# A change to a kernel

A Trainium2 kernel in raw Bass. Each change is traced through the code before it is run; then its result is given, and at the end why.

## The inputs

From the reference program:

~~~python
D_MODEL = 1024
BATCH = 1
SEQ = 1024
DEPTH = 1
DEC_BATCH = 1
DEC_SEQ = 32
PAST_LEN = 128
CHUNK = 64
PLE_DIM = 256
MIX_WIDTH = D_MODEL
CONV_CH = MIX_WIDTH // 2
POOL_CH = MIX_WIDTH - CONV_CH
CONV_K = 31
POOL_WINDOWS = (2, 4, 8, 16)
N_POOL_GROUPS = len(POOL_WINDOWS)
POOL_GROUP = POOL_CH // N_POOL_GROUPS
POOL_HIST = max(POOL_WINDOWS) - 1
IN_COLS = 2 * CONV_CH + POOL_CH
N_EXPERT_GROUPS = 4
EXPERTS_PER_GROUP = 8
N_EXPERTS = N_EXPERT_GROUPS * EXPERTS_PER_GROUP
TOP_K = 2
D_EXPERT = D_MODEL // 2
DISPATCH_BLOCK = 128
EPS = 1e-6
kernel_name = "hybrid_conv_pool_hmoe_stream_step"
~~~

The reference program's inputs, by name, type and shape:

~~~text
x_prompt: float32 [1, 1024, 1024]
x_sample: float32 [1, 32, 1024]
state_conv: float32 [1, 1, 30, 512]
state_pool: float32 [1, 1, 15, 512]
p_prompt: float32 [1, 1, 1024, 256]
p_sample: float32 [1, 1, 32, 256]
g_mix: float32 [1, 1024]
w_in: float32 [1, 1024, 1536]
w_dw: float32 [1, 31, 512]
b_dw: float32 [1, 512]
g_conv_ln: float32 [1, 512]
b_conv_ln: float32 [1, 512]
w_pw: float32 [1, 512, 512]
b_pw: float32 [1, 512]
w_pool: float32 [1, 4, 128, 128]
pool_scale: float32 [1, 512]
w_out: float32 [1, 1024, 1024]
g_ffn: float32 [1, 1024]
w_route_group: float32 [1, 1024, 4]
b_route_group: float32 [1, 4]
w_route_expert: float32 [1, 1024, 32]
b_route_expert: float32 [1, 32]
w_exp_gate: float32 [1, 32, 1024, 512]
w_exp_up: float32 [1, 32, 1024, 512]
w_exp_down: float32 [1, 32, 512, 1024]
g_ple: float32 [1, 1024]
w_ple_gate: float32 [1, 1024, 1024]
b_ple_gate: float32 [1, 1024]
w_ple_proj: float32 [1, 256, 1024]
g_final: float32 [1024]
~~~

## The kernel

This version passes the check below. Parts that the changes do not touch are left out, as marked.

~~~python
from contextlib import ExitStack
import concourse.bass as bass
from concourse import mybir
F32, F32R = mybir.dt.float32, mybir.dt.float32r
BF16, I32 = mybir.dt.bfloat16, mybir.dt.int32
ACT, ALU, AX = mybir.ActivationFunctionType, mybir.AluOpType, mybir.AxisListType
P = 128
D, SEQ, DEC, CH = 1024, 1024, 32, 512
PLE, TAPS, POOL_HIST, POOL_GROUPS = 256, 31, 15, 4
CONV_HIST = TAPS - 1
GROUPS, PER_GROUP, D_EXP = 4, 8, 512
EXPERTS = GROUPS * PER_GROUP
EPS = 1e-6
KD = D // P
KE = D_EXP // P
KC = CH // P
GAP = 32
SAMPLE = SEQ + GAP
TILES = (SAMPLE + DEC + P - 1) // P
ROWS = TILES * P
COLS = SAMPLE + DEC
CHUNKS = 3
CHUNK_AT = (0, 384, 640, COLS)
assert GAP >= CONV_HIST
P_BDW, P_GLN, P_BLN, P_BPW, P_SCALE = TAPS, TAPS + 1, TAPS + 2, TAPS + 3, TAPS + 4
P_CHIST = TAPS + 5
P_PHIST = P_CHIST + CONV_HIST
P_ALL = P_PHIST + POOL_HIST
BLOCK, SIDES = 64, P // 64
MAX_BLOCKS = (SEQ + DEC + BLOCK - 1) // BLOCK
MAX_EXTRA = 2 * (SEQ + DEC) // BLOCK
ITEMS = EXPERTS + MAX_EXTRA
PIECE = 2048
SLOTS = 3
# ... lines 35 to 41 stand in the diff
    return pe.matmul(out, x_lo, w_hi, start=False, stop=stop)
GU, DOWN = (0, 1, 2, 3), (4, 5)
PIECES = GU + DOWN
LANDED = (32, 32, 32, 32, 16, 16)
def piece_from(eng, S, s, dst, e, loaded):
    if s in GU:
        rows = slice(2 * P * s, 2 * P * s + 2 * P)
        for m in range(2):
            eng.dma_start(dst.rearrange("p (k m n) -> p k m n", k=2, m=2)[:, :, m, :],
                          S.w_experts[m][0, e, rows, :].rearrange("o (k p) n -> p (o k) n", p=P)).then_inc(loaded, 16)
    else:
        first = 2 * P * (s - DOWN[0])
        eng.dma_start(dst.rearrange("p (k n) -> p k n", k=2),
                      S.w_experts[2][0, e, first:first + 2 * P, :].rearrange("o (k p) n -> p (o k) n", p=P))\
           .then_inc(loaded, 16)
def load_piece(eng, S, s, n, slot, e):
    if type(n) is not int or n >= 2:
        eng.wait_ge(S.raw_loaded[s], (n - 1) * LANDED[s])
    if type(n) is not int:
        eng.sem_inc(S.waits_met, 1)
    if type(n) is not int or n >= 3:
        eng.wait_ge(S.w_ready[s], n - 1)
    if type(n) is not int:
        eng.sem_inc(S.waits_met, 1)
    piece_from(eng, S, s, S.raw[:, slot, s, :], e, S.raw_loaded[s])
def copy_piece(eng, S, n, s, items):
    eng.wait_ge(S.raw_loaded[s], n * LANDED[s])
    eng.wait_ge(S.w_used[s], items)
    raw = S.raw[:, bass.ds((n + 1) % 2, 1), s, :]
    copy = eng.copy if s in (0, 2, 4) else eng.tensor_copy
    copy(S.work[s][:, :], raw).then_inc(S.w_ready[s], 1)
# ... lines 73 to 89 left out
def late_project(pe, S, t, ps):
    pe.wait_ge(S.proj_w_loaded, 32)
    for h in range(2):
        for k in range(PLE // P):
            half = slice(h * 512, (h + 1) * 512)
            last = pe.matmul(ps[:, half], S.p_late[:, t - LATE, k, :], S.late_w[:, k, half], start=(k == 0), stop=(k == PLE // P - 1))
    last.then_inc(S.late_projected, 1)
def late_leave(act, S, t, ps):
    act.wait_ge(S.late_projected, t - LATE + 1)
    act.activation(S.late_rows[t - LATE], ps, ACT.Copy).then_inc(S.late_left, 1)
# ... lines 100 to 105 left out
BATCHES = tuple((t,) for t in range(TILES))
# ... lines 107 to 124 left out
def front(nc, S, i):
# ... lines 126 to 131 left out
    rows_of = [min(P, COLS - t * P) for t in range(TILES)]
    half = lambda h: slice(h * HALF, (h + 1) * HALF)
    with ExitStack() as ctx:
# ... lines 135 to 138 left out
        ss, ms, rstd = sb("ss1", [P, TILES]), sb("ms1", [P, TILES]), sb("rstd1", [P, TILES])
        ss2, ms2, rstd2 = sb("ss4", [P, TILES]), sb("ms4", [P, TILES]), sb("rstd4", [P, TILES])
        S.rstd_ffn = rstd2
        ln_var, ln_rstd = sb("conv_var", [P, TILES]), sb("conv_rstd", [P, TILES])
        w_route = sb("w_route", [P, KD, GROUPS + EXPERTS])
        with ExitStack() as over:
            S.p_rows, S.proj_w = sb("p_rows", [P, TILES, PLE], F32, over), sb("ple_proj", [P, PLE // P, D], F32, over)
# ... lines 146 to 183 left out
        bank = [ctx.enter_context(nc.psum_tensor(f"bank{b}", [P, 512], F32)) for b in range(5)]
# ... lines 185 to 212 left out
        S.x2_stored, S.h2_stored = x2_stored, h2_stored
        last_ready, last_turned, last_left = sem("last_rows_ready"), sem("last_rows_turned"), sem("last_rows_left")
        taps_of = [(c, slice(0, SPLIT)) for c in range(KC)] + [(c, slice(SPLIT, COLS)) for c in range(KC)]
        with nc.Block(no_gpsimd_drain=True) as block:
            @block.sync
            def _(sp):
                def load_x(t):
# ... lines 220 to 223 left out
                    if t < TILES - 1:
# ... lines 225 to 246 left out
                for t in range(DEEP, TILES):
# ... lines 248 to 250 left out
                sp.wait_ge(turned, 2 * TILES)
# ... lines 252 to 265 left out
                sp.wait_ge(norm_ready, TILES)
# ... lines 267 to 283 left out
                def load_x2(t):
# ... lines 285 to 287 left out
                    if t < TILES - 1:
# ... lines 289 to 297 left out
                def load_projection():
                    sp.wait_ge(conv_done, 2 * KC)
                    sp.wait_ge(tail_read, 2 * KC)
                    sp.dma_start(S.p_rows[:, 0:TILES - 1, :], i["p_prompt"][0, 0].rearrange("(t p) n -> p t n", p=P))\
# ... lines 302 to 304 left out
                    sp.dma_start(S.p_rows[GAP:GAP + DEC, TILES - 1, :], i["p_sample"][0, 0]).then_inc(S.sample_loaded, 16)
# ... lines 306 to 308 left out
                for t in range(TILES):
# ... lines 310 to 313 left out
                    if t + 3 < TILES:
                        load_x2(t + 3)
                    if t == TILES - 2:
# ... lines 317 to 320 left out
                for j in range(2):
                    sp.wait_ge(x2_stored[j], 16 * ((TILES + 2 - j) // 3))
                sp.wait_ge(h2_stored[1], 16 * (TILES // 2))
            @block.gpsimd
            def _(pool):
# ... lines 326 to 394 left out
                pool.memset(S.p_rows[:, TILES - 1, :], 0.0).then_inc(S.p_cleared, 1)
# ... lines 396 to 404 left out
                pool.wait_ge(x2_stored[0], 16 * (TILES // 3))
                pool.wait_ge(h2_ready, TILES - 2)
# ... lines 407 to 740 left out
            def _(dve):
# ... lines 742 to 863 left out
                def last_gain(h):
                    dve.wait_ge(added, 2 * TILES - 1 + h)
                    if h == 0:
                        dve.wait_ge(var_sum, PARTED)
                    dve.tensor_tensor(last_rows[:, half(h)], x2[(TILES - 1) % 3][:, half(h)], gain2[:, half(h)], ALU.mult)\
# ... lines 869 to 1106 left out
            def _(pe):
# ... lines 1108 to 1119 left out
                def z_products(c, s, n):
# ... lines 1121 to 1123 left out
                    if c == 0 and s == "g":
                        pe.wait_ge(lo_ready, (6, 10, 2 * TILES)[n])
# ... lines 1126 to 1259 left out
                def last_turn(j):
# ... lines 1261 to 1263 left out
                    else:
                        pe.wait_ge(scaled, PARTED)
                        pe.wait_ge(var_ready, TILES)
# ... lines 1267 to 1270 left out
                def last_route(j):
                    pe.wait_ge(last_left, j + 1)
                    for k in range(j * KH, (j + 1) * KH):
                        last = pe.matmul(S.ps_route[:, TILES - 1, :], last_t[:, k, :], w_route[:, k, :],
# ... lines 1275 to 1359 left out
def tables(sb):
    T, E = TILES, EXPERTS
# ... lines 1362 to 1369 left out
    t.tri, t.ones = sb("earlier", [P, P], BF16), sb("ones_b", [P, P], BF16)
# ... lines 1371 to 1373 left out
def routing_tables(pool, S):
    T, E, t, made = TILES, EXPERTS, S.tables, S.tables_made
# ... lines 1376 to 1416 left out
def routing(nc, S):
    T, E, G, C8 = TILES, EXPERTS, GROUPS, PER_GROUP
    with ExitStack() as ctx:
# ... lines 1420 to 1452 left out
        KP = PLE // P
# ... lines 1454 to 1463 left out
        with nc.Block(no_gpsimd_drain=True) as block:
            @block.sync
            def _(sp):
# ... lines 1467 to 1469 left out
                for s in PIECES:
                    piece_from(sp, S, s, S.work[s], slice(0, 1), S.first_loaded[s // DOWN[0]])
# ... lines 1472 to 1474 left out
                for t in range(LATE):
# ... lines 1476 to 1481 left out
                gather_tokens(pool, S, 0)
            @block.scalar
            def _(act):
                def leave_p(t):
                    act.wait_ge(p_turned, t + 1)
                    if 2 <= t < LATE:
                        act.wait_ge(projected, 2 * t - 2)
                    out = p_t[t % 2][:, :, :] if t < LATE else S.p_late[:, t - LATE, :, :]
                    act.activation(out, ps_pt[t % 2][:, :, :], ACT.Copy).then_inc(p_left, 1)
                def leave_proj(t, halves=(0, 1)):
                    if t >= SLOTS:
                        act.wait_ge(proj_stored[t % SLOTS], t // SLOTS * 16)
                    for h in halves:
                        half = slice(h * 512, (h + 1) * 512)
                        act.wait_ge(projected, 2 * t + h + 1)
                        act.activation(proj_out[t % SLOTS][:, half], ps_proj[:, half], ACT.Copy).then_inc(proj_left, 1)
                leave_p(0)
                leave_p(1)
                leave_proj(0)
                leave_p(2)
                leave_proj(1, (0,))
                act.wait_ge(to_exp, 1)
                act.activation(g4[:, :, :], g4[:, :, :], ACT.Exp).then_inc(exp_ready, 1)
                act.activation(m2[:, :], m2[:, :], ACT.Exp).then_inc(exp_ready, 1)
                leave_proj(1, (1,))
                leave_p(3)
                leave_proj(2)
# ... lines 1509 to 1518 stand in the diff
                    if t < T - 1:
                        pe.wait_ge(p_loaded, 16)
                    else:
                        pe.wait_ge(sample_loaded, 16)
                    if t >= 2:
                        pe.wait_ge(p_left, t - 1)
                    for k in range(KP):
                        last = pe.transpose(ps_pt[t % 2][:, k, :], p_rows[:, t, k * P:(k + 1) * P], S.ident[:, :])
                    last.then_inc(p_turned, 1)
                def project(t, h, ks=range(KP)):
                    if ks[0] == 0:
                        pe.wait_ge(p_left, t + 1)
                        if t > 0:
                            pe.wait_ge(proj_left, 2 * t + h - 1)
                    for k in ks:
                        half = slice(h * 512, (h + 1) * 512)
                        last = pe.matmul(ps_proj[:, half], p_t[t % 2][:, k, :], proj_w[:, k, half],
                                         start=(k == 0), stop=(k == KP - 1))
                    if k == KP - 1:
                        last.then_inc(projected, 1)
                def count_tokens():
                    for t in range(T):
                        pe.matmul(ps_count_col, ohs[:, :, t], tab.ones[:, 0:1], start=(t == 0), stop=(t == T - 1))
                    for t in range(T):
                        last = pe.matmul(ps_count_row, tab.ones[:, 0:E], ohs[:, :, t], start=(t == 0), stop=(t == T - 1))
                    last.then_inc(ranked, 1)
                def rank_tokens():
# ... lines 1546 to 1556 left out
                turn_p(0)
                turn_p(1)
                pe.wait_ge(proj_w_loaded, 16)
                project(0, 0)
                project(0, 1)
                turn_p(2)
                project(1, 0)
                pe.wait_ge(to_rank, 1)
                count_tokens()
                rank_tokens()
                project(1, 1, (0,))
                pe.wait_ge(to_rank, 2)
                pe.matmul(ps_order, S.ones[0:E, 0:E], order_diag[0:E, :], start=True, stop=True).then_inc(ranked, 1)
                pe.wait_ge(to_rank, 3)
                pe.matmul(ps_rank[:, :, :], block_rows[0:E, :], tab.sums[0:E, 0:E].unsqueeze(1).to_broadcast([E, T, E]),
                          start=False, stop=True).then_inc(ranked, 1)
                pe.wait_ge(to_rank, 4)
                pe.matmul(ps_ends, block_rows[0:E, :], tab.sums[0:E, E:], start=True, stop=True).then_inc(ranked, 1)
                pe.matmul(ps_expert, tab.expert_row[0:E, :], at_order[0:E, :], start=True, stop=True).then_inc(ranked, 1)
                project(1, 1, (1,))
                turn_p(3)
                project(2, 0)
                project(2, 1)
                pe.wait_ge(to_place, 1)
                list_tokens(0)
                pe.wait_ge(to_place, 2)
                list_tokens(1).then_inc(placed, 1)
                turn_p(4)
                project(3, 0)
                pe.wait_ge(to_place, 3)
# ... lines 1587 to 1597 stand in the diff
                def step(ins):
                    links[0] += 1
                    ins.then_inc(chain, 1)
                    dve.wait_ge(chain, links[0])
                tt = lambda o, a, b, op: step(dve.tensor_tensor(o, a, b, op))
                ts = lambda o, a, s1, s2, o1, o2=None: step(
                    dve.tensor_scalar(o, a, s1, s2, o1) if o2 is None else dve.tensor_scalar(o, a, s1, s2, o1, o2))
                stt = lambda o, a, s, b, o1, o2: step(dve.scalar_tensor_tensor(o, a, s, b, o1, o2))
                red = lambda o, a, op: step(dve.tensor_reduce(o, a, AX.X, op))
                def argfirst(out, values, best, n, work):
                    tt(work, values, bc(best.unsqueeze(2), [P, T, n]), ALU.is_equal)
                    tt(work, bc(tab.idx_off[:, 0:n].unsqueeze(1), [P, T, n]), work, ALU.mult)
                    red(out, work, ALU.min)
                tt(lg[:, 0:T - 1, :], S.ps_route[:, 0:T - 1, :], bc(bias[:, :].unsqueeze(1), [P, T - 1, G + E]), ALU.add)
                stt(lg[:, T - 1, :], S.ps_route[:, T - 1, :], S.rstd_ffn[:, T - 1:T], bias[:, :], ALU.mult, ALU.add)
                red(best[:, :], lg[:, :, 0:G], ALU.max)
                argfirst(gsel[:, :], lg[:, :, 0:G], best[:, :], G, g4[:, :, :])
                tt(g4b[:, :, :], bc(tab.idx_off[:, 0:G].unsqueeze(1), [P, T, G]), bc(gsel[:, :].unsqueeze(2), [P, T, G]), ALU.is_equal)
                tt(e32[:, :, :, :], lg[:, :, G:].rearrange("p t (g e) -> p t g e", g=G),
                   bc(g4b[:, :, :].unsqueeze(3), [P, T, G, C8]), ALU.mult)
                red(esel[:, :, :], e32[:, :, :, :].rearrange("p t g e -> p t e g"), ALU.add)
                red(m1[:, :], esel[:, :, :], ALU.max)
                argfirst(eid[:, 0, :], esel[:, :, :], m1[:, :], C8, e8[:, :, :])
                tt(e8[:, :, :], bc(tab.idx_off[:, 0:C8].unsqueeze(1), [P, T, C8]), bc(eid[:, 0, :].unsqueeze(2), [P, T, C8]),
                   ALU.is_equal)
                stt(e8b[:, :, :], e8[:, :, :], -1e30, esel[:, :, :], ALU.mult, ALU.add)
                red(m2[:, :], e8b[:, :, :], ALU.max)
                argfirst(eid[:, 1, :], e8b[:, :, :], m2[:, :], C8, e8[:, :, :])
# ... lines 1626 to 1677 left out
                ts(tokens_low[:, :], ps_items[:, :], tab.own_side[:, :], None, ALU.add)
                step(dve.tensor_copy(S.item_tokens[:, :], tokens_low[:, :]))
                dve.sem_inc(S.tokens_ready, 1)
                step(dve.tensor_copy(S.last_item[:, :], n1[:, :]))
                tt(out_rows[:, :], slot[:, :], kept[:, :, :].rearrange("p k t -> p (k t)"), ALU.add)
                step(dve.tensor_copy(S.out_row[:, :, :].rearrange("p k t -> p (k t)"), out_rows[:, :]))
                dve.wait_ge(ranked, 5)
                step(dve.tensor_copy(S.expert_at[:, :], ps_expert))
                dve.wait_ge(placed, 2)
                step(dve.tensor_copy(S.item_expert[:, :], flat_tot[:, 0:ITEMS + 1]))
                dve.wait_ge(exp_ready, 2)
                red(gw[:, :], g4[:, :, :], ALU.add)
                step(dve.reciprocal(gw[:, :], gw[:, :]))
                ts(best[:, :], m2[:, :], 1.0, None, ALU.add)
                step(dve.reciprocal(best[:, :], best[:, :]))
                tt(S.gate[:, 0, :], best[:, :], gw[:, :], ALU.mult)
                tt(S.gate[:, 1, :], S.gate[:, 0, :], m2[:, :], ALU.mult)
def experts(nc, S, ple_gate, ple_proj, gains):
    with ExitStack() as ctx:
        sb = lambda n, s, d=F32: ctx.enter_context(nc.sbuf_tensor(n, s, d))
        sem = lambda n: S.stack.enter_context(nc.semaphore(n))
        work, w_ready, w_used = S.work, S.w_ready, S.w_used
        x = S.x_tokens
        x_t = sb("x_turned", [P, KD // SIDES, P])
        act_g, hid = sb("act_gate", [P, D_EXP // SIDES]), sb("hidden", [P, D_EXP // SIDES])
        h_t = sb("h_turned", [P, KE // SIDES, P])
        y, y_end = sb("y_tile", [P, D // SIDES]), sb("y_tile_end", [P, D // SIDES])
        psum = lambda n, s: ctx.enter_context(nc.psum_tensor(n, s, F32))
# ... lines 1706 to 1712 stand in the diff
        y_left, y_stored = sem("y_left"), sem("y_stored")
        final_of = lambda eng: eng.value_load(S.last_item[0:1, 0:1], min_val=EXPERTS - 1, max_val=ITEMS - 1)
        expert_of = lambda eng, i: eng.value_load(S.item_expert[0:1, bass.ds(i, 1)], min_val=0, max_val=EXPERTS - 1)
        side = [slice(j * BLOCK, (j + 1) * BLOCK) for j in range(SIDES)]
        share = lambda width, j: slice(j * width // SIDES, (j + 1) * width // SIDES)
        with nc.Block(no_gpsimd_drain=True) as block:
            @block.sync
            def _(sp):
                for s in (0, 1, 2):
                    load_piece(sp, S, s, 2, 1, slice(2, 3))
                sp.dma_start(S.late_w[:, :, :], ple_proj).then_inc(S.proj_w_loaded, 16)
                def load_set(n, slot):
                    e = sp.value_load(S.expert_at[0:1, bass.ds(n, 1) if type(n) is not int else slice(n, n + 1)],
                                      min_val=0, max_val=EXPERTS - 1)
                    for s in PIECES:
                        load_piece(sp, S, s, n, slot, bass.ds(e, 1))
                half = FIXED + (EXPERTS - FIXED) // 4 * 2
                with sp.Fori(FIXED, half, 2) as n:
                    for odd in range(2):
                        load_set(n + odd, odd)
                for rows, src, loaded in zip((S.g_ple_rows, S.b_ple_rows, S.g_final_rows), gains,
                                             (S.g_ple_loaded, S.ple_rows_loaded, S.ple_rows_loaded)):
                    sp.dma_start(rows[:, :], src.partition_broadcast(P)).then_inc(loaded, 16)
                with sp.Fori(half, EXPERTS - 1, 2) as n:
                    for odd in range(2):
                        load_set(n + odd, odd)
                load_set(EXPERTS - 1, 0)
                for s in range(4):
# ... lines 1741 to 1746 left out
                for j in range(SLOTS):
                    sp.wait_ge(S.proj_stored[j], 16 * len(range(j, LATE, SLOTS)))
                sp.wait_ge(S.x2_stored[2], 16 * (TILES // 3))
# ... lines 1750 to 1766 left out
            def _(act):
# ... lines 1768 to 1785 left out
                def iteration(i, first=False, final=False):
                    e = 0 if first else expert_of(act, i)
                    if not final:
                        take(expert_of(act, i + 1), e, GU[0::2], i + 1)
                    act.wait_ge(w_used[GU[3]], i + 1)
                    act.activation(act_g[:, :], ps_gu[:, 0, :], ACT.Silu).then_inc(silu_ready, 1)
                    if not final:
                        leave_x(i + 1)
                    if not first:
                        take(e, expert_of(act, i - 1), DOWN[0:1], i)
                        leave_y(i - 1)
                        if not final:
                            store_y(i - 1)
                    act.wait_ge(hid_turned, i + 1)
                    act.activation(h_t[:, :, :], ps_h[:, :, :], ACT.Copy).then_inc(ht_ready, 1)
                    if final:
                        store_y(i - 1)
                def gate_hi(s):
                    act.wait_ge(S.raw_loaded[s], LANDED[s] * (EXPERTS - 1) + 16)
                    act.wait_ge(w_ready[s], EXPERTS)
                    act.activation(S.ple_hi[s][:, :], S.raw[:, 1, s, :], ACT.Copy).then_inc(S.ple_hi_ready, 1)
                act.sem_inc(y_left, 1)
                act.sem_inc(y_stored, 16 * SIDES)
                leave_x(0)
                iteration(0, first=True)
                with act.Fori(1, end) as i:
                    iteration(i)
                iteration(end, final=True)
                leave_y(end, y_end)
                store_y(end, y_end)
                gate_hi(2)
# ... lines 1817 to 1822 stand in the diff
                def take(now, before, slots, items):
                    with dve.If(now != before):
                        for s in slots:
                            copy_piece(dve, S, now, s, items)
                def iteration(i, first=False, final=False):
                    e = 0 if first else expert_of(dve, i)
                    if not final:
                        later = expert_of(dve, i + 1)
                        take(later, e, GU[1:2], i + 1)
                    dve.wait_ge(silu_ready, i + 1)
                    dve.tensor_tensor(hid[:, :], ps_gu[:, 1, :], act_g[:, :], ALU.mult).then_inc(hid_ready, 1)
                    if not final:
                        take(later, e, GU[3:4], i + 1)
                    if not first:
                        take(e, expert_of(dve, i - 1), DOWN[1:2], i)
                iteration(0, first=True)
                with dve.Fori(1, end) as i:
                    iteration(i)
                iteration(end, final=True)
                for j in range(SLOTS):
                    dve.wait_ge(S.proj_stored[j], 16 * len(range(j, LATE, SLOTS)))
                for n, s in enumerate((0, 1)):
                    dve.wait_ge(S.raw_loaded[s], LANDED[s] * (EXPERTS - 1) + 16)
                    dve.wait_ge(w_ready[s], EXPERTS)
                    dve.tensor_copy(S.ple_hi[s][:, :], S.raw[:, 1, s, :]).then_inc(S.ple_split, 1)
                    dve.wait_ge(S.ple_split, 2 * n + 1)
                    dve.wait_ge(w_ready[DOWN[s]], EXPERTS)
                    gate_lo(dve, S, s)
# ... lines 1851 to 1854 left out
            def _(pe):
# ... lines 1856 to 1861 left out
                def gate_up(i, e, first=False):
# ... lines 1863 to 1867 left out
                    for s in GU:
# ... lines 1869 to 1872 left out
                        for k in (2 * s, 2 * s + 1):
                            w = work[s].rearrange("p (k m n) -> p k m n", k=2, m=2)[:, k % 2, :, :]
# ... lines 1875 to 1879 left out
                def down(i, e):
                    pe.wait_ge(ht_ready, i + 1)
                    pe.wait_ge(y_left, i + 1)
                    for s in DOWN:
                        pe.wait_ge(w_ready[s], e + 1)
                        for k in range(2 * (s - DOWN[0]), 2 * (s - DOWN[0]) + 2):
                            w = work[s].rearrange("p (k n) -> p k n", k=2)[:, k % 2, :]
                            of, c = divmod(k, KE // SIDES)
                            for j in range(SIDES):
                                last = pe.matmul(ps_y[side[j], :], h_t[:, c, side[of]], w[:, share(D, j)],
                                                 start=(k == 0), stop=(k == KE - 1))
                        last.then_inc(w_used[s], 1)
                def turn_hid(i):
                    pe.wait_ge(hid_ready, i + 1)
                    for k in range(KE // SIDES):
                        last = pe.transpose(ps_h[:, k, :], hid[:, k * P:(k + 1) * P], S.ident[:, :])
                    last.then_inc(hid_turned, 1)
                turn_x(0)
                gate_up(0, 0, first=True)
                turn_x(1)
                turn_hid(0)
                pe.wait_ge(S.first_loaded[1], sum(LANDED[s] for s in DOWN))
                for s in DOWN:
                    pe.sem_inc(w_ready[s], 1)
                with pe.Fori(1, end) as i:
                    gate_up(i, expert_of(pe, i))
                    turn_x(i + 1)
                    down(i - 1, expert_of(pe, i - 1))
                    turn_hid(i)
                gate_up(end, EXPERTS - 1)
                down(end - 1, expert_of(pe, end - 1))
                turn_hid(end)
                down(end, EXPERTS - 1)
                late_project(pe, S, LATE, ps_late[1])
# ... lines 1914 to 1919 stand in the diff
    whole = [slice(0, D)]
    cols_in = lambda t: halves if t == 0 else whole
    cols_out = lambda t: halves if t == LAST else whole
    n_in = lambda t, j=0: j + 1 if t == 0 else t + 2
    n_out = lambda t, j=0: t + 1 + j
    done_in = lambda t: n_in(t, len(cols_in(t)) - 1)
    done_out = lambda t: n_out(t, len(cols_out(t)) - 1)
    with ExitStack() as ctx:
        sb = lambda n, s, d=F32: ctx.enter_context(nc.sbuf_tensor(n, s, d))
        sem = lambda n: S.stack.enter_context(nc.semaphore(n))
        room = S.room
        x2, y1, y2, x3, h3 = S.x2_in, room[0:2], room[2:4], room[4:7], room[7]
        proj = lambda t: S.proj_in[t % 2] if t < LATE else S.late_rows[t - LATE]
        more = [w[:, h * D:(h + 1) * D] for w in S.work for h in range(2)]
        out, junk, sgm, x4 = more[0:2], more[2:4], more[4], more[5]
        g_rows, b_rows, f_rows = S.g_ple_rows, S.b_ple_rows, S.g_final_rows
        h_hi, h_lo = ([sb(f"{n}{j}", [P, KD, P], F32R) for j in range(2)] for n in ("h3t_hi", "h3t_lo"))
        ss, ms, rstd = (sb(n, [P, 2, T + 1]) for n in ("ss6", "ms6", "rstd6"))
        psum = lambda n, s: ctx.enter_context(nc.psum_tensor(n, s, F32))
        ps_g, ps_h = [psum(f"ps_gate{j}", [P, D]) for j in range(2)], [psum(f"ps_h3t{j}", [P, KD, P]) for j in range(2)]
        y1_in, y2_in, out_stored = S.y1_in, S.y2_in, [sem(f"out_stored{j}") for j in range(2)]
        proj_loaded = S.proj_loaded
        x3_part, x3_ready, h3_ready, gates = (sem(n) for n in ("x3_part", "x3_ready", "h3_ready", "gates_ready"))
        turned, hi_ready, lo_ready, sig_ready = S.turned, S.hi_ready, S.lo_ready, S.sig_ready
        half_tiles, sigmoids = 2 * T, KC * CHUNKS
        squared, mean_ready, rstd_ready, x2_loaded = S.squared, S.mean_ready, S.rstd_ready, S.x2_loaded
        means_so_far = (len(BATCHES), T)
        x2_of = lambda t: 16 * len(range(t % 3, T, 3)) + t // 3 * 16 + 16
# ... lines 1948 to 1952 left out
        with nc.Block() as block:
            @block.sync
            def _(sp):
# ... lines 1956 to 1974 left out
                for t in range(T):
                    if t + 4 < T:
                        load_x2(t + 4)
                    if t + 2 < LATE:
# ... lines 1979 to 2000 left out
                    if t + 1 < T:
                        power(0, t + 1)
                    if t > 0:
                        power(1, t - 1)
                power(1, LAST)
            @block.scalar
            def _(act):
                def square3(t):
                    act.wait_ge(x3_ready, done_in(t))
                    if t > 0:
                        act.wait_ge(squared[0], T + t)
                    act.activation(junk[0], x3[t % 3], ACT.Square, accum_out=ss[:, 0, t:t + 1]).then_inc(squared[0], 1)
                def square4(t, j):
                    cols = cols_out(t)[j]
                    act.wait_ge(x4_ready, n_out(t, j))
                    if t > 0:
                        act.wait_ge(squared[1], T + t)
                    act.activation(junk[1][:, cols], x4[:, cols], ACT.Square, accum_out=ss[:, 1, t + j:t + j + 1])\
                       .then_inc(squared[1], 1)
                def to_hi(t):
                    for j, cols in enumerate(cols_in(t)):
                        ks = slice(cols.start // P, cols.stop // P)
                        act.wait_ge(turned, half_tiles + n_in(t, j))
                        if t >= 2:
                            act.wait_ge(gates, t - 1)
                        act.activation(h_hi[t % 2][:, ks, :], ps_h[t % 2][:, ks, :], ACT.Copy).then_inc(hi_ready, 1)
                def sigmoid(t, j):
# ... lines 2028 to 2036 stand in the diff
                        sigmoid(t - 1, 0)
                    if t + 1 < T:
                        square3(t + 1)
                        to_hi(t + 1)
                    if t > 0:
                        square4(t - 1, 0)
                for j in range(2):
                    sigmoid(LAST, j)
                    square4(LAST, j)
            @block.vector
            def _(dve):
                def combine(t, j):
                    cols = cols_in(t)[j]
                    s, n = t % 3, n_in(t, j)
                    if t >= 3:
                        dve.wait_ge(x4_ready, done_out(t - 3))
                        dve.wait_ge(squared[0], T + t - 2)
                    if j == 0:
                        dve.wait_ge(x2_loaded[t % 3], x2_of(t))
                        dve.wait_ge(y1_in[t % 2], loads_of(t))
                    dve.scalar_tensor_tensor(x3[s][:, cols], y1[t % 2][:, cols], S.gate[:, 0, t:t + 1], x2[t % 2][:, cols],
                                             ALU.mult, ALU.add).then_inc(x3_part, 1)
                    if j == 0:
                        dve.wait_ge(y2_in[t % 2], loads_of(t))
                    dve.wait_ge(x3_part, n)
                    dve.scalar_tensor_tensor(x3[s][:, cols], y2[t % 2][:, cols], S.gate[:, 1, t:t + 1], x3[s][:, cols],
                                             ALU.mult, ALU.add).then_inc(x3_ready, 1)
# ... lines 2064 to 2081 left out
                def bias(t, j):
# ... lines 2083 to 2089 left out
                    dve.scalar_tensor_tensor(sgm[:, cols], ps_g[t % 2][:, cols], rstd[:, 0, t:t + 1], b_rows[:, cols],
                                             ALU.mult, ALU.add).then_inc(biased, 1)
                def finish(t, j):
                    cols = cols_out(t)[j]
                    dve.wait_ge(sig_ready, sigmoids + n_out(t, j))
                    if t < LATE:
                        dve.wait_ge(proj_loaded[t % 2], loads_of(t))
                    else:
                        dve.wait_ge(S.late_left, t - LATE + 1)
# ... lines 2099 to 2124 left out
                    finish(t - 1, 0)
                    if t + 1 < T:
                        mean(0, t + 1)
                        to_lo(t + 1, 0)
                    mean(1, t - 1)
                    final(t - 1, 0)
                bias(LAST, 0)
                finish(LAST, 0)
                dve.wait_ge(squared[1], T + T)
                dve.tensor_scalar(ss[:, 0, T:T + 1], ss[:, 1, LAST:T], 1.0 / D, EPS, ALU.mult, ALU.add).then_inc(mean_ready[1], 1)
                bias(LAST, 1)
                finish(LAST, 1)
                dve.wait_ge(squared[1], T + T + 1)
                dve.wait_ge(mean_ready[1], means_so_far[1] + T)
                dve.scalar_tensor_tensor(ms[:, 1, LAST:T], ss[:, 1, T:T + 1], 1.0 / D, ss[:, 0, T:T + 1], ALU.mult, ALU.add)\
                   .then_inc(mean_ready[1], 1)
                final(LAST, 0)
                final(LAST, 1)
            @block.tensor
            def _(pe):
                def turn_h(t, j):
                    cols = cols_in(t)[j]
                    pe.wait_ge(h3_ready, n_in(t, j))
                    if t >= 2:
                        pe.wait_ge(lo_ready, half_tiles + done_in(t - 2))
                    for k in range(cols.start // P, cols.stop // P):
                        last = pe.transpose(ps_h[t % 2][:, k, :], h3[:, k * P:(k + 1) * P], S.ident[:, :])
                    last.then_inc(turned, 1)
# ... lines 2153 to 2166 stand in the diff
                    for k in range(KH):
# ... lines 2168 to 2174 stand in the diff
                    for k in range(KH, KD):
                        for half in halves:
                            last = product(t, k, half)
                    last.then_inc(gates, 1)
                pe.wait_ge(biased, done_out(LAST - 2))
                pe.wait_ge(lo_ready, half_tiles + n_in(LAST))
                for half in halves:
                    for k in range(KD):
                        last = product(LAST, k, half)
                    last.then_inc(gates, 1)
def build(nc, i, o):
    S = Shared()
    S.x2_rows = nc.dram_tensor("x2_rows", [ROWS, D], F32).ap()
    S.h2_rows = nc.dram_tensor("h2_rows", [ROWS, D], F32).ap()
    S.proj_rows = nc.dram_tensor("proj_rows", [ROWS, D], F32).ap()
    S.y_rows = nc.dram_tensor("y_rows", [ITEMS * BLOCK, D], F32).ap()
    S.conv_p, S.pool_p, S.conv_s, S.pool_s = o["conv_p"], o["pool_p"], o["conv_s"], o["pool_s"]
    with ExitStack() as whole:
        S.stack = whole
        sb = lambda n, s, d=F32, at=whole: at.enter_context(nc.sbuf_tensor(n, s, d))
        S.ident, S.ones, S.minus_half = sb("ident", [P, P]), sb("ones", [P, P]), sb("minus_half", [P, 4])
        S.zero = sb("zero_rows", [P, P])
        S.route_bias = sb("route_bias", [P, GROUPS + EXPERTS])
        S.mix_w_loaded = whole.enter_context(nc.semaphore("mix_w_loaded"))
        S.p_cleared, S.p_loaded, S.sample_loaded, S.proj_w_loaded = (
            whole.enter_context(nc.semaphore(n)) for n in ("p_cleared", "p_loaded", "p_sample_loaded", "proj_w_loaded"))
        S.waits_met = whole.enter_context(nc.semaphore("waits_met"))
        S.routed = whole.enter_context(nc.semaphore("routed"))
        S.squared, S.mean_ready, S.rstd_ready = (
            [whole.enter_context(nc.semaphore(f"{n}{j}")) for j in range(2)] for n in ("squared", "mean_ready", "rstd_ready"))
        S.turned, S.hi_ready, S.lo_ready, S.sig_ready = (
            whole.enter_context(nc.semaphore(n)) for n in ("turned", "hi_ready", "lo_ready", "sig_ready"))
        S.proj_loaded = [whole.enter_context(nc.semaphore(f"proj_loaded{j}")) for j in range(2)]
        S.x2_loaded = [whole.enter_context(nc.semaphore(f"x2_loaded{j}")) for j in range(3)]
        S.raw_loaded, S.w_ready, S.w_used = (
            [whole.enter_context(nc.semaphore(f"{n}{s}")) for s in PIECES] for n in ("raw_loaded", "w_ready", "w_used"))
        S.ple_hi_ready, S.ple_split = (whole.enter_context(nc.semaphore(n)) for n in ("ple_hi_ready", "ple_split"))
        S.w_experts = (i["w_exp_gate"], i["w_exp_up"], i["w_exp_down"])
        S.par = sb("par", [P, KC, P_ALL])
# ... lines 2214 to 2218 left out
        S.work = [weights[:, s, :] for s in PIECES]
        S.first_loaded = [whole.enter_context(nc.semaphore(f"first_{n}_loaded")) for n in ("gate_up", "down")]
        S.tables_made = whole.enter_context(nc.semaphore("tables_made"))
# ... lines 2222 to 2228 left out
        S.conv, S.pooled = part(COLS, KC), part(COLS, KC)
        S.w_pw, S.w_pool = part(CH, KC), part(P, KC)
        S.state_rows = region[0:90, at[0]:at[0] + CH]
        S.diag = [region[:, at[0] + CH + j * P:at[0] + CH + (j + 1) * P] for j in range(2)]
        assert at[0] + CH + 2 * P <= 6 * PIECE
        S.state_stored, S.y_cleared = (whole.enter_context(nc.semaphore(n)) for n in ("state_stored", "y_cleared"))
        S.room = [region[:, j * D:(j + 1) * D] for j in range(12)]
        S.w_in = i["w_in"][0].rearrange("(k p) n -> p k n", p=P)
        with ExitStack() as routed:
            S.route_bank = routed.enter_context(nc.psum_tensor("ps_route", [P, 512], F32))
            S.ps_route = S.route_bank[:, 0:TILES * (GROUPS + EXPERTS)].rearrange("p (t n) -> p t n", n=GROUPS + EXPERTS)
            front(nc, S, i)
            mixer.close()
            S.ple_hi = [sb(f"ple_hi{s}", [P, PIECE], F32R) for s in range(4)]
            S.ple_lo = [sb(f"ple_lo{s}", [P, PIECE], F32R) for s in range(2)]
            late_room, _ = sb("late_room", [P, 6 * PIECE]), sb("weights_and_tables", [P, 6 * PIECE + 2 * D])
            S.room = [late_room[:, j * D:(j + 1) * D] for j in range(12)]
            S.x2_in, S.proj_in = S.room[8:10], S.room[10:12]
            S.gate, S.out_row = sb("gates", [P, 2, TILES]), sb("out_rows", [P, 2, TILES], I32)
            S.last_item, S.item_expert = sb("last_item", [P, 1], I32), sb("item_expert", [P, ITEMS + 1], I32)
            S.item_tokens, S.expert_at = sb("item_tokens", [P, ITEMS], I32), sb("expert_at", [P, EXPERTS], I32)
            S.ids, S.x_tokens = sb("token_ids", [P, 1], I32), sb("x_tokens", [P, D // SIDES])
            S.ids_ready, S.tokens_ready, S.x_gathered = (
                whole.enter_context(nc.semaphore(n)) for n in ("ids_ready", "tokens_ready", "x_gathered"))
            S.p_late = sb("p_late", [P, TILES - LATE, PLE // P, P])
            S.late_projected, S.late_left = whole.enter_context(nc.semaphore("late_projected")), whole.enter_context(nc.semaphore("late_left"))
            blocks = lambda w: w[0].rearrange("(k p) n -> p k n", p=P)
            S.proj_stored = [whole.enter_context(nc.semaphore(f"proj_stored{j}")) for j in range(SLOTS)]
# ... lines 2257 to 2263 stand in the diff
        embedding_gate(nc, S, o["y_prompt"], o["y_sample"])
_OUTS = {
    "y_prompt": (1, SEQ, D), "y_sample": (1, DEC, D), "conv_p": (1, 1, CONV_HIST, CH), "pool_p": (1, 1, POOL_HIST, CH),
    "conv_s": (1, 1, CONV_HIST, CH), "pool_s": (1, 1, POOL_HIST, CH),
}
def kernel(**inputs):
    import numpy as np
    import concourse.bacc as bacc
    from concourse.bass_utils import run_bass_kernel_spmd
    nc = bacc.Bacc("TRN2", target_bir_lowering=False, num_devices=1)
    arrays = {n: np.ascontiguousarray(a) for n, a in inputs.items()}
    ins = {n: nc.dram_tensor(n, a.shape, mybir.dt.from_np(a.dtype), kind="ExternalInput").ap() for n, a in arrays.items()}
    outs = {n: nc.dram_tensor(n, s, F32, kind="ExternalOutput").ap() for n, s in _OUTS.items()}
    build(nc, ins, outs)
    r = run_bass_kernel_spmd(nc, [arrays], core_ids=[0])
    return tuple(r.results[0][n] for n in _OUTS)
~~~

## The check

Each version is built for the chip and then run in the instruction-level simulator with its race detector on. The run must end, and the outputs must be finite and agree with the reference within bounds. A version can fail by a data race, a semaphore race, a deadlock, NaN or inf, wrong values, a read of memory that it has not written, or a refusal by the build. The simulator fills memory that was never written with NaN and refuses most reads of bytes that still belong to an earlier tile.

## Change 1, to the kernel above

~~~diff
--- before.py
+++ after.py
@@ -35,7 +35,7 @@
 FIXED = 3
 FIRST = 1 << 22
 NEAREST = 1.5 * BLOCK * 2 ** 23
-LATE = 5
+LATE = 4
 def matmul3(pe, out, x_hi, x_lo, w_hi, w_lo, start, stop):
     pe.matmul(out, x_hi, w_hi, start=start, stop=False)
     pe.matmul(out, x_hi, w_lo, start=False, stop=False)
@@ -1509,10 +1509,8 @@
                 leave_p(4)
                 leave_p(5)
                 leave_proj(3)
-                leave_p(6)
-                leave_p(7)
-                leave_proj(4)
-                leave_p(8)
+                for t in range(6, T):
+                    leave_p(t)
             @block.tensor
             def _(pe):
                 def turn_p(t):
@@ -1587,11 +1585,8 @@
                 pe.matmul(flat_tot[:, 0:ITEMS + 1], owners[:, :], S.ident[:, 0:ITEMS + 1], start=True, stop=True).then_inc(placed, 1)
                 turn_p(5)
                 project(3, 1)
-                turn_p(6)
-                project(4, 0)
-                turn_p(7)
-                project(4, 1)
-                turn_p(8)
+                for t in range(6, T):
+                    turn_p(t)
             @block.vector
             def _(dve):
                 links = [0]
@@ -1706,7 +1701,7 @@
         ps_x, ps_gu = psum("ps_x", [P, KD // SIDES, P]), psum("ps_gate_up", [P, 2, D_EXP // SIDES])
         ps_h, ps_y = psum("ps_h", [P, KE, P])[:, 0:KE // SIDES, :], psum("ps_y", [P, D // SIDES])
         ps_late = [psum(f"ps_late{j}", [P, D])[:, :] for j in range(2)]
-        S.ps_late = ps_late[1]
+        S.ps_late = ps_late[0]
         x_gathered = S.x_gathered
         x_turned, xt_ready = sem("x_turned"), sem("xt_ready")
         silu_ready, hid_ready, hid_turned, ht_ready = (sem(n) for n in ("silu_ready", "hid_ready", "hid_turned", "ht_ready"))
@@ -1817,6 +1812,7 @@
                 late_leave(act, S, LATE, ps_late[1])
                 gate_hi(3)
                 late_leave(act, S, LATE + 1, ps_late[0])
+                late_leave(act, S, LATE + 2, ps_late[1])
             @block.vector
             def _(dve):
                 end = final_of(dve)
@@ -1914,6 +1910,8 @@
                 late_project(pe, S, LATE + 1, ps_late[0])
                 pe.wait_ge(S.late_left, 1)
                 late_project(pe, S, LATE + 2, ps_late[1])
+                pe.wait_ge(S.late_left, 2)
+                late_project(pe, S, LATE + 3, ps_late[0])
 def embedding_gate(nc, S, y_prompt, y_sample):
     T, LAST = TILES, TILES - 1
     halves = [slice(0, 512), slice(512, D)]
@@ -2028,9 +2026,9 @@
                     cols = cols_out(t)[j]
                     act.wait_ge(biased, n_out(t, j))
                     act.activation(sgm[:, cols], sgm[:, cols], ACT.Sigmoid).then_inc(sig_ready, 1)
-                late_leave(act, S, LATE + 2, S.ps_late)
+                late_leave(act, S, LATE + 3, S.ps_late)
                 to_hi(0)
-                late_leave(act, S, LATE + 3, ps_g[1][:, :])
+                late_leave(act, S, LATE + 4, ps_g[1][:, :])
                 square3(0)
                 for t in range(T):
                     if t > 0:
@@ -2153,14 +2151,14 @@
                 def product(t, k, half):
                     return matmul3(pe, ps_g[t % 2][:, half], h_hi[t % 2][:, k, :], h_lo[t % 2][:, k, :],
                                    weights(S.ple_hi, k, half), weights(S.ple_lo, k, half), k == 0, k == KD - 1)
-                late_project(pe, S, LATE + 3, ps_g[1])
+                late_project(pe, S, LATE + 4, ps_g[1])
                 turn_h(0, 0)
                 turn_h(0, 1)
                 for t in range(LAST):
                     if t == 0:
                         pe.wait_ge(S.ple_split, 6)
                     if t == 1:
-                        pe.wait_ge(S.late_left, 4)
+                        pe.wait_ge(S.late_left, 5)
                     if t >= 2:
                         pe.wait_ge(biased, done_out(t - 2))
                     pe.wait_ge(lo_ready, half_tiles + n_in(t, 0))
@@ -2168,7 +2166,7 @@
                         for half in halves:
                             product(t, k, half)
                     if t == 0:
-                        pe.wait_ge(S.late_left, 3)
+                        pe.wait_ge(S.late_left, 4)
                     turn_h(t + 1, 0)
                     if t == 0:
                         pe.wait_ge(lo_ready, half_tiles + n_in(0, 1))
@@ -2257,7 +2255,7 @@
             routing(nc, S)
         S.ple_lo += [sb(f"ple_lo{s}", [P, PIECE], F32R) for s in range(2, 4)]
         S.late_w, S.g_final_rows = sb("late_ple_proj", [P, PLE // P, D]), sb("g_final_rows", [P, D])
-        S.late_rows = [w[:, h * D:(h + 1) * D] for w in S.work[3:5] for h in range(2)]
+        S.late_rows = [w[:, h * D:(h + 1) * D] for w in S.work[3:6] for h in range(2)][0:TILES - LATE]
         S.ple_rows_loaded, S.g_ple_loaded = (whole.enter_context(nc.semaphore(n)) for n in ("ple_rows_loaded", "g_ple_loaded"))
         S.y1_in, S.y2_in = ([whole.enter_context(nc.semaphore(f"{n}{j}")) for j in range(2)] for n in ("y1_gathered", "y2_gathered"))
         experts(nc, S, blocks(i["w_ple_gate"]), blocks(i["w_ple_proj"]), (i["g_ple"][0], i["b_ple_gate"][0], i["g_final"]))
~~~

### Trace

1. The diff in order.
 - `LATE` 5 to 4: `p_late`, the proj rows, the `range(LATE)` loops and the `t < LATE` choices shift.
 - Routing, scalar: `leave_proj(4)` goes; `leave_p(6..8)` runs as a loop.
 - Routing, tensor: `project(4, 0/1)` goes; `turn_p(6..8)` runs as a loop.
 - `S.ps_late` becomes `ps_late[0]`.
 - Experts, scalar: one more `late_leave`, LATE+2 from `ps_late[1]`.
 - Experts, tensor: wait `late_left` 2, then LATE+3 into `ps_late[0]`.
 - Gate block, scalar: LATE+3 from `S.ps_late`, LATE+4 from `ps_g[1]`.
 - Gate block, tensor: LATE+4 into `ps_g[1]`; the `late_left` waits become 5 and 4.
 - `late_rows` takes five halves of `work[3:6]`.

2. Sizes. SAMPLE is 1056 and TILES is (1056+32+127)//128 = 9. Late tiles are now 4..8, five of them. `p_late` is [128, 5, 2, 128] fp32, 5 KiB per partition against 4, a growth of 1 KiB. `late_rows` has six halves cut to five, so index 4 (tile 8) is `work[5][:, 0:1024]`. All indices 0..4 exist.

3. Does routing still make progress? `turn_p(4)` needs `p_left` 3. `project(3, 0)` needs `p_left` 4 and `proj_left` 5, met by `leave_p(3)` and `leave_proj(2)`. `leave_p(4)` needs `p_turned` 5; tile 4 is no longer below LATE, so it writes `p_late[:, 0]` without the `projected` wait that protects `p_t[0]`. `turn_p(5)` needs `p_left` 4 and `project(3, 1)` needs `proj_left` 6, both met. `leave_p(5)` needs `p_turned` 6. `leave_proj(3)` needs `projected` 7 and 8, both made by project 3, and `proj_stored[0]` 16 from tile 0. `turn_p(6)` needs `p_left` 5, `turn_p(7)` 6 and `turn_p(8)` 7, each supplied by the matching `leave_p`. No cycle appears.

4. Proj stores: `16 * len(range(j, LATE, SLOTS))` gives 32, 16, 16 for tiles 0..3, which agrees with stores at t = 0, 3 / 1 / 2. The store loop is `for t in range(LATE)`; its body is left out. `proj(t)` and `finish` both switch at LATE, so tile 4 takes `late_rows[0]`.

5. Is `work[5]` free when tile 8 is written there? Its last weight reader is `down(end, ...)` on the tensor engine, ahead of the late projections. The Trainium skill's TensorE page says matmuls start and complete in program order, so `late_projected` 5 implies those reads are over. The DVE's copy into `work[5]` precedes them through `w_ready[5]`. In the gate block `more[0:6]` covers `work[0..2]` only. This use closes.

6. Experts handshakes. Tensor: LATE into `ps_late[1]`, LATE+1 into `[0]`, wait `late_left` 1, LATE+2 into `[1]`, wait `late_left` 2, LATE+3 into `[0]`. Scalar leaves LATE from `[1]`, LATE+1 from `[0]` and LATE+2 from `[1]`, with `late_projected` 1, 2, 3. Each overwrite follows its evacuation, and the counts line up. When the experts code ends, tile LATE+3 still sits in `ps_late[0]`; its reader is the first scalar instruction of the gate block.

7. Which banks is that? The experts' PSUM tensors in order: `ps_x` 4 x 128 fp32, one bank (0); `ps_gate_up` 2 x 256, one bank (1); `ps_h` 4 x 128, one bank (2); `ps_y` 512, one bank (3); `ps_late0` 1024, banks 4-5; `ps_late1`, banks 6-7. The gate block: `ps_gate0` 0-1, `ps_gate1` 2-3, `ps_h3t0` 4-5, `ps_h3t1` 6-7. All eight banks are taken, so an overlap is unavoidable. With allocation in order, `ps_late[0]` is `ps_h[0]` and `ps_late[1]` is `ps_h[1]`. The base code's waits agree with this map: `late_left` 3, the evacuation of `ps_late[1]`, stood before `turn_h(1, 0)`, the first write of `ps_h[1]`.

8. Question: what orders the first write of `ps_h[0]` after the read of LATE+3? Tensor order in the gate block: `late_project(pe, S, LATE + 4, ps_g[1])`, which waits only on `proj_w_loaded`; then `turn_h(0, 0)`, whose waits are `pe.wait_ge(h3_ready, n_in(t, j))` with n_in(0, 0) = 1, and no `lo_ready` wait since t < 2. It transposes into `ps_h[0][:, 0:4, :]`, bank 4. `turn_h(0, 1)` likewise writes bank 5. The changed wait, `late_left` 4, comes at t == 0 after the first KH products and before `turn_h(1, 0)`, so it guards banks 6-7, which were evacuated earlier. It arrives after banks 4-5 have been overwritten.

9. Could `h3_ready` carry the order indirectly? DVE makes h3 from x3, which `combine(0, j)` builds after `x2_loaded` and `y1_in`/`y2_in`. The h3 lines are left out, but the scalar order bounds them: `late_leave(LATE+3)`, `to_hi(0)`, `late_leave(LATE+4)`, `square3(0)`. `to_hi(0)` waits on `turned`, which `turn_h(0, 0)` raises, so h3 for tile 0 cannot need any scalar result from `to_hi(0)` onward. A printed wait on `late_left` by DVE exists only in `finish` for t >= LATE. The y stores precede the late leaves on the scalar queue, so gathers that follow the stores order nothing after LATE+3. No printed edge runs from this read to `turn_h(0, 0)`.

10. Consequence. The scalar engine reads banks 4-5 while TensorE may write them. The skill's PSUM page says such a pair on one bank and quadrant collides, and that hardware neither arbitrates nor stalls. Gathers probably delay h3 beyond the read, so values may well come out right, but timing is not an ordering.

11. The other bank reuse: LATE+4 goes to `ps_g[1]`, banks 2-3, the former `ps_h` and `ps_y`, and is guarded by `late_left` 5 before the products of tile 1. Five leaves raise exactly 5. This closes.

12. Weighing: routing, counts, rows and space hold. The swap of `S.ps_late` to `ps_late[0]` leaves tile LATE+3 in the banks that `turn_h(0, ...)` writes first, with the `late_left` wait one tile too late. The forecast is a data race in PSUM, present on every schedule as a missing edge.

Verdict before the run: it fails with a data race (chance of passing: 8 in 100).

### Result

The version failed with a data race.

~~~text
PsumBankConflict: PSUM bank conflict (core 0): PE WRITE(ps_h3t0) and the earlier Activation READ(ps_late0) both use PSUM bank 4, partitions 0-31, and nothing orders them: the earlier instruction is Activation instruction #697 and engine PE is only synchronized with Activation instructions through #696.
Prior Instruction I-5763 : ACT Activation wait:S[late_projected]>=4 out=[dt.float32@weights_set+9216:[[12288, 128], [1, 1024]]] in=[dt.float32@ps_late0_set:[[1024, 128], [1, 1024]], 0, 1, 0] func=ActivationFunctionType.Copy  update:S[late_left]++1
Current Instruction I-6179 :  PE Matmult wait:S[h3_ready]>=1 out=[dt.float32@ps_h3t0_set:[[1024, 128], [1, 128]]] in=[dt.float32@ident_set:[[128, 128], [1, 128]], dt.float32@late_room_set+7168:[[12288, 128], [1, 128]]] start_tensor_calc=True stop_tensor_calc=True is_transpose=True tile_size=(128, 128) tile_position=(0, 0) 
~~~

## Trying a fix

Step 8 found this fault: bank 4 of `ps_late0`, read at `late_projected` >= 4, is rewritten through `ps_h3t0` after only `h3_ready` >= 1. Activation #697 must precede `turn_h(0, 0)`; moving the misplaced `late_left` 4 wait there supplies that and still covers `ps_h3t1`.

~~~diff
--- before.py
+++ after.py
@@ -2153,4 +2153,5 @@
                                    weights(S.ple_hi, k, half), weights(S.ple_lo, k, half), k == 0, k == KD - 1)
                 late_project(pe, S, LATE + 4, ps_g[1])
+                pe.wait_ge(S.late_left, 4)
                 turn_h(0, 0)
                 turn_h(0, 1)
@@ -2166,6 +2167,4 @@
                         for half in halves:
                             product(t, k, half)
-                    if t == 0:
-                        pe.wait_ge(S.late_left, 4)
                     turn_h(t + 1, 0)
                     if t == 0:
~~~

The fourth leave needs only `late_projected` 4, raised by the experts' tensor code, and precedes `to_hi(0)` on the scalar queue, so the earlier wait closes banks 4-5 without a cycle. Count 4 also includes the earlier read of banks 6-7, and the wait for 5 still guards `ps_g[1]`. The remaining risk is a second fault past the stopping point, most likely in left-out users of `work[5]` or of the proj rows. A pass is likely. Chance of passing: 87 in 100.

The patched version passed the check.

The pass, in the simulator and not on a chip, confirms that the earlier `late_left` 4 wait supplies the missing order and that no second fault showed. It cures the fault without surplus order. The alternation of the experts' two buffers is another place to mend. No run tested either hunk alone.

## Why change 1 failed

Before the change, the tile carried over the block boundary sat in `ps_late[1]`, and the `late_left` 3 wait before `turn_h(1, 0)` protected it.

The rule comes from the Trainium skill's PSUM page: a TensorE write against a ScalarE read of one bank and quadrant is not arbitrated, so a chip is exposed too. Whether timing would make the two meet is not run.

The trace in hindsight. Step 8 decided it: the first `late_left` wait that covers the read of LATE+3 stands behind the first write of those banks. The bank count of step 7, made from declaration order, is confirmed for bank 4.

Step 9 rested partly on left-out h3 lines; the message's statement of how far PE is synchronized with Activation instructions settles that doubt. Step 10's remark that gathers probably delay h3 is a guess and stays not run. The patched version keeps the routing, row and semaphore counts that steps 2 to 6 and 11 closed, and passes with them.

To carry over. When a PSUM buffer is evacuated in a later block, and a change alters how many tiles alternate between two buffers, map the last buffer onto the next block's banks and check that a wait, or another order, puts the evacuation before the first write to those banks, not merely that a wait's count was updated.
